# A change to a kernel

A Trainium2 kernel in raw Bass. Each change is traced through the code before it is run; then its result is given, and at the end why.

## The inputs

From the reference program:

~~~python
D_MODEL = 1024
BATCH = 1
SEQ = 512
DEPTH = 2
CHUNK = 64
Q_BLOCK = 128
N_BUCKETS = 32
MAX_DISTANCE = 128
EPS = 1e-6
A_HEADS = D_MODEL // 256
A_QK_DIM = 64
A_V_DIM = 2 * A_QK_DIM
A_WIDTH = A_HEADS * A_V_DIM
CONV_CH = D_MODEL // 2
CONV_WIDTH = 31
EVEN_IN = 3 * A_WIDTH + 2 * CONV_CH
GLA_HEADS = 4
GLA_KEY = D_MODEL // 2
GLA_VAL = D_MODEL
GLA_DK = GLA_KEY // GLA_HEADS
GLA_DV = GLA_VAL // GLA_HEADS
GATE_RANK = 16
GATE_TAU = 16.0
ODD_IN = 2 * GLA_KEY + 2 * GLA_VAL + GATE_RANK
PEER_HEADS = 8
N_KEYS = 128
N_EXPERTS = N_KEYS * N_KEYS
PEER_TOPK = 16
PEER_KEY_DIM = 256
PEER_HALF = PEER_KEY_DIM // 2
TOKEN_BLOCK = 128
kernel_name = "hybrid_diffattn_conformer_gla_peer"
_drawn_inputs = setup_inputs
def setup_inputs(seed: int = 0) -> dict:
    key = jax.random.key(seed)
    ks = iter(jax.random.split(key, 32))
    f32 = jnp.float32
    n_even = (DEPTH + 1) // 2
    n_odd = DEPTH // 2
    def nrm(shape, scale):
        return jax.random.normal(next(ks), shape, f32) * scale
    def gain(shape):
        return 1.0 + nrm(shape, 0.02)
    return {
        "x": nrm((BATCH, SEQ, D_MODEL), 1.0),
        "rel_bias": nrm((N_BUCKETS, A_HEADS), 0.1),
        "ln_mix": gain((DEPTH, D_MODEL)),
        "ln_ffn": gain((DEPTH, D_MODEL)),
        "even_w_in": nrm((n_even, D_MODEL, EVEN_IN), D_MODEL ** -0.5),
        "lam_q1": nrm((n_even, A_QK_DIM), 0.1),
        "lam_k1": nrm((n_even, A_QK_DIM), 0.1),
        "lam_q2": nrm((n_even, A_QK_DIM), 0.1),
        "lam_k2": nrm((n_even, A_QK_DIM), 0.1),
        "subln_g": gain((n_even, A_V_DIM)),
        "conv_w": nrm((n_even, CONV_WIDTH, CONV_CH), CONV_WIDTH ** -0.5),
        "conv_b": nrm((n_even, CONV_CH), 0.02),
        "conv_ln_g": gain((n_even, CONV_CH)),
        "conv_ln_b": nrm((n_even, CONV_CH), 0.02),
        "even_w_out": nrm((n_even, A_WIDTH + CONV_CH, D_MODEL), (A_WIDTH + CONV_CH) ** -0.5),
        "odd_w_in": nrm((n_odd, D_MODEL, ODD_IN), D_MODEL ** -0.5),
        "w_gate2": nrm((n_odd, GATE_RANK, GLA_KEY), GATE_RANK ** -0.5),
        "b_gate2": nrm((n_odd, GLA_KEY), 0.1),
        "gla_norm_g": gain((n_odd, GLA_DV)),
        "odd_w_out": nrm((n_odd, GLA_VAL, D_MODEL), GLA_VAL ** -0.5),
        "peer_w_query": nrm((DEPTH, D_MODEL, PEER_HEADS * PEER_KEY_DIM), D_MODEL ** -0.5),
        "peer_sub_keys": nrm((DEPTH, PEER_HEADS, 2, N_KEYS, PEER_HALF), PEER_HALF ** -0.5),
        "peer_u": nrm((DEPTH, N_EXPERTS, D_MODEL), D_MODEL ** -0.5),
        "peer_v": nrm((DEPTH, N_EXPERTS, D_MODEL), 0.25),
        "ln_final": gain((D_MODEL,)),
    }
def setup_inputs(seed=0):
    import zlib
    import numpy as np
    out = dict(_drawn_inputs(seed))
    spreads = {}
    factors = {'lam_q1': 63.302,
     'conv_ln_g': 2.825,
     'conv_ln_b': 3.035,
     'gla_norm_g': 14.551,
     'ln_final': 8.117,
     'ln_ffn': 3.034,
     'subln_g': 2.951}
    for name, (base, spread) in spreads.items():
        noise = np.random.default_rng([zlib.crc32(name.encode()), seed]).standard_normal(out[name].shape)
        drawn = base * np.exp(spread * noise) if base else spread * noise
        out[name] = __import__('jax').numpy.asarray(drawn.astype(out[name].dtype))
    for name, factor in factors.items():
        out[name] = (out[name] * factor).astype(out[name].dtype)
    return out
~~~

## The kernel

This version passes the check below. Parts that the changes do not touch are left out, as marked.

~~~python
import math
from contextlib import ExitStack
import numpy as np
import concourse.bass as bass
from concourse import mybir
F32 = mybir.dt.float32
BF16 = mybir.dt.bfloat16
U32 = mybir.dt.uint32
ALU = mybir.AluOpType
ACT = mybir.ActivationFunctionType
AX = mybir.AxisListType.X
P = 128
D = 1024
T = 512
KD = D // P
TT = T // P
EPS = 1e-6
HEADS = 4
DV = 128
QK = 64
CT = 4
TAPS = 31
LAM_INIT = 0.8 - 0.6 * math.exp(0.0)
NEG = -1e30
CHUNK = 64
NCH = T // CHUNK
DVG = 256
RANK = 16
TAU = 16.0
PH = 8
TOPK = 16
NK = 128
REL = 640
TPG = 4
NG = NK // TPG
STREAM = 2 * NK
RING = 8
CHK = 32
GT = 1
TD = T - GT * P
DT = TT - GT
NCK = TD // CHK
BT = 8
NB = TD // BT
NBUF = 5
NST = NCK - 2
B0 = NK // 2 + 8
HEAD_DOTS = 9
V_DOTS = 5
HG_GROUP = 5
CAND = 128
C_GAIN = 0
C_SUBG = C_GAIN + 4 * KD
C_CONVW = C_SUBG + 1
C_CONVB = C_CONVW + CT * TAPS
C_LNG = C_CONVB + CT
C_LNB = C_LNG + CT
C_GLAG = C_LNB + CT
C_LAM = C_GLAG + 2
NCOL = C_LAM + 4
K_ID = 0
K_IOTA = K_ID + P
K_SFX = K_IOTA + P
K_ONE = K_SFX + P
K_IND = K_ONE + P
NCONST = K_IND + 2
A_RAW = 0
A_HI = 8192
A_LO = 12288
A_XS = 16384
A_PICK = 20480
A_X = A_PICK + 3 * TT * P
A_GR = A_X + 4096 + 3072 + 256
A_SMALL = A_GR + 2 * TPG * TD
A_RING = A_SMALL + 2176
ARENA = A_RING + NBUF * D
def build(nc, x_d, cols_d, const_d, hot_d, relb_d, wmix_d, wz_d, wg2_d, wq_d, u_d, ur0_d, ur1_d, v0_d, v1_d,
          gffn_d, lnf_d, out_d):
    gate_d = nc.dram_tensor("gate_scratch", [NG, P, NST, TPG * CHK], F32).ap()
    h_d = nc.dram_tensor("h_scratch", [NG, P, TPG * TD], F32).ap()
    ur_d, v_d = (ur0_d, ur1_d), (v0_d, v1_d)
    vr_d = [v.rearrange("n g (q d) -> (n g q) d", q=TPG) for v in v_d]
    skew_d = nc.dram_tensor("skew_scratch", [HEADS, P, REL], F32).ap()
    with ExitStack() as ctx:
        def sb(name, shape, dt=F32):
            return ctx.enter_context(nc.sbuf_tensor(name, shape, dt))
        def sem(name):
            return ctx.enter_context(nc.semaphore(name))
# ... lines 89 to 96 left out
        epsc = sb("epsc", [P, 1])
# ... lines 98 to 107 left out
        nmax = sb("nmax", [P, 16, 2])
# ... lines 109 to 115 left out
        ps = ctx.enter_context(nc.psum_tensor("ps", [P, 8, 512], F32))
        def view(at, *shape):
            n = int(np.prod(shape))
            v = arena[:, at:at + n]
            if len(shape) == 1:
                return v
            names = "abcd"[:len(shape)]
            return v.rearrange(f"p ({' '.join(names)}) -> p {' '.join(names)}", **dict(zip(names[1:], shape[1:])))
        def viewb(at, *shape):
            n = int(np.prod(shape)) // 2
            v = arena[:, at:at + n].bitcast(BF16)
            names = "abcd"[:len(shape)]
            return v.rearrange(f"p ({' '.join(names)}) -> p {' '.join(names)}", **dict(zip(names[1:], shape[1:])))
        ident = const[:, K_ID:K_ID + P]
        iota = const[:, K_IOTA:K_IOTA + P]
        ones = const[:, K_ONE:K_ONE + P]
        raw = [view(A_RAW + 4096 * s, TPG, D) for s in range(2)]
        rawf = [view(A_RAW + 4096 * s, TPG * D) for s in range(2)]
        wblk = [view(A_RAW + 4096 * s, KD, 512) for s in range(2)]
# ... lines 135 to 145 left out
        m_v = view(12288, TT, 512)
        m_up = view(22528, CT, TAPS - 1 + T)
        m_y = view(24704, CT, T)
        m_cat = view(26752, KD, T)
        m_xs = view(26752, TT, D)
        m_bias = view(30848, HEADS, T)
        m_ao = view(32896, TT, 512)
        m_sig = view(32896, CT, T)
        m_sq = view(22528, CT, T)
        m_e = view(34944, 2, 2, 512)
        m_pT = view(36992, 2, 512)
        m_tab = view(34944, HEADS, REL)
        m_std = m_cat[:, 0]
        m_rs = m_cat[:, 1]
        m_junk = view(38016, P)
        m_hot = view(30848, REL)
        m_rbb = view(30848 + REL, HEADS, P)
        g_qT = view(8192, HEADS, T)
        g_k = view(10240, TT, 512)
# ... lines 165 to 235 left out
        tr_free = sem("tr_free")
# ... lines 237 to 244 left out
        cstd_ready = sem("cstd_ready")
        cn_ready = sem("cn_ready")
        conv_out = sem("conv_out")
        l_done = sem("l_done")
        l_read = sem("l_read")
        nm_ready = sem("nm_ready")
# ... lines 251 to 253 left out
        pt_out = sem("pt_out")
        ao_done = sem("ao_done")
        ao_out = sem("ao_out")
# ... lines 257 to 300 left out
        Z_BLOCK = NB0
        U0 = 20
        CONST_DMAS = 16 * 3
# ... lines 304 to 307 left out
        def _(sp):
# ... lines 309 to 314 left out
            def block_load(b):
                if b >= 2:
                    sp.wait_ge(*used_at[b - 2])
                if b == Z_BLOCK:
                    sp.dma_start(wblk[b % 2][:, :, 0:RANK], wz_d).then_inc(w_in[b % 2], 16)
                else:
                    n = b if b < Z_BLOCK else b - 1
                    sp.dma_start(wblk[b % 2], wmix_d[n]).then_inc(w_in[b % 2], 16)
            def peer_loads(L):
                T0, G0 = STREAM * L, 2 * NG * L
# ... lines 325 to 328 left out
                def head_load(h):
                    sp.wait_ge(s_done, h + (PH * L + 1))
                    sp.dma_start(qk_w, wq_d[L, h]).then_inc(wq_in, 16)
                def stream_load(src, g, s):
                    sp.wait_ge(hi_ready, T0 + TPG * (g - 1))
                    sp.wait_ge(lo_ready, T0 + TPG * (g - 1))
                    sp.dma_start(rawf[s], src).then_inc(raw_in[s], 16)
                with sp.Fori(0, PH) as h:
                    head_load(h)
# ... lines 338 to 342 left out
                def gates_load(g, s):
                    sp.dma_start(grf[s], gate_d[g]).then_inc(gh_in[s], 16)
# ... lines 345 to 389 left out
            def gather(L, g):
                n = 2 * P * L + g
                if n >= NBUF:
                    pool.wait_ge(gat_free, n - NBUF + 1)
                if g < P and g % TOPK == 0:
                    pool.wait_ge(eidx_ready, PH * L + g // TOPK + 1)
                at = bass.IndirectOffsetOnAxis(ap=eidx[:, g % P:g % P + 1], axis=0)
                pool.indirect_dma_start(ring[n % NBUF], None, ur_d[L] if g < P else vr_d[L], at).then_inc(gat_in[n % NBUF], 16)
# ... lines 398 to 405 left out
        def _(act):
# ... lines 407 to 414 left out
            def norm(k):
                for tt in range(TT):
                    if k == 0:
                        act.wait_ge(x_in[tt], 16)
                    else:
                        act.wait_ge(x_new, TT * (k - 1) + tt + 1)
                    act.activation((m_xs if k == 0 else xs)[:, tt], x[:, tt], ACT.Square, accum_out=ss[:, tt:tt + 1])
                act.drain()
                act.activation(std[:], ss[:], ACT.Sqrt, bias=epsc[:], scale=1.0 / D).then_inc(norm_std, 1)
            def norm_out(k):
                for kd in range(KD):
                    act.wait_ge(xt_done, KD * k + kd + 1)
                    act.activation(xnT[:, kd], ps[:, kd % 2], ACT.Copy,
                                   scale=cols[:, C_GAIN + KD * k + kd:C_GAIN + KD * k + kd + 1]).then_inc(xt_out, 1)
            unit = [0]
            def unit_out(dst, func=ACT.Copy, scale=1.0, rows=P):
                j = unit[0]
                unit[0] += 1
                act.wait_ge(p_done, j + 1)
                act.activation(dst, ps[0:rows, j % 2], func, scale=scale).then_inc(p_free, 1)
            def mixer0():
                act.wait_ge(prep, 1)
                norm(0)
                act.wait_ge(setup_mm, 1)
                act.activation(lame[:], ps[:, 7, 0:2], ACT.Exp).then_inc(setup_ev, 1)
                norm_out(0)
                for n in range(2):
# ... lines 442 to 444 left out
                        else:
                            unit_out(m_sig[:, 2 * n + c - 2], ACT.Sigmoid)
                for n, dst in enumerate((m_qT, m_kT, m_v)):
                    for c in range(4):
                        unit_out(dst[:, c])
                def exps(u):
                    act.wait_ge(nm_ready, u + 1)
                    n = P * (u // HEADS + 1)
                    for s in range(2):
                        act.activation(m_e[:, u % 2, s, 0:n], m_e[:, u % 2, s, 0:n], ACT.Exp,
                                       bias=nmax[:, u, s:s + 1], accum_out=esum[:, u, s:s + 1]).then_inc(e_ready, 1)
                def evac(u):
                    n = P * (u // HEADS + 1)
                    act.wait_ge(pt_done, u + 1)
                    if u >= 2:
                        act.wait_ge(ao_done, u - 1)
                    act.activation(m_pT[:, u % 2, 0:n], ps[:, 6, 0:n], ACT.Copy).then_inc(pt_out, 1)
                    if u + 1 < 16:
                        exps(u + 1)
                    act.wait_ge(ao_done, u + 1)
                    act.activation(m_ao[:, u // HEADS, (u % HEADS) * DV:(u % HEADS + 1) * DV],
                                   ps[:, 7, (u % 2) * DV:(u % 2 + 1) * DV], ACT.Copy)
                    if u:
                        act.drain()
                    act.activation(m_junk, ps[:, 7, (u % 2) * DV:(u % 2 + 1) * DV], ACT.Square,
                                   accum_out=hss[:, u:u + 1]).then_inc(ao_out, 1)
                exps(0)
                for u in range(16):
                    if u == 1:
                        for ct in range(CT):
                            act.wait_ge(yc_ready, ct + 1)
                            act.activation(m_sq[:, ct], m_y[:, ct], ACT.Square).then_inc(sq_ready, 1)
                    evac(u)
                    if u == 8:
                        act.wait_ge(st_done, 2)
                        act.activation(m_std, ps[:, 1], ACT.Sqrt, bias=epsc[:], scale=1.0 / (CT * P)).then_inc(cstd_ready, 1)
                    if u == 11:
                        for ct in range(CT):
                            act.wait_ge(cn_ready, ct + 1)
                            act.activation(m_cat[:, CT + ct], m_y[:, ct], ACT.Silu, bias=cols[:, C_LNB + ct:C_LNB + ct + 1],
                                           scale=cols[:, C_LNG + ct:C_LNG + ct + 1]).then_inc(conv_out, 1)
                act.drain()
                act.activation(hstd[:], hss[:], ACT.Sqrt, bias=epsc[:], scale=1.0 / DV).then_inc(hstd_ready, 1)
            def mixer1():
                norm(2)
                norm_out(2)
                unit_out(g_z[0:RANK], rows=RANK)
                for tt in range(TT):
                    j = unit[0]
                    unit[0] += 1
                    act.wait_ge(p_done, j + 1)
                    act.activation(g_rl[:, tt], ps[:, j % 2], ACT.Relu, scale=-1.0)
                    act.activation(g_ab[:, tt], ps[:, j % 2], ACT.Abs).then_inc(p_free, 1)
                act.drain()
                act.activation(g_ab, g_ab, ACT.Exp, scale=-1.0)
                act.drain()
                act.activation(g_ab, g_ab, ACT.Ln, bias=1.0).then_inc(lg_abs, 1)
                for h in range(HEADS):
                    unit_out(g_qT[:, h], scale=float(P) ** -0.5)
                for tt in range(TT):
                    unit_out(g_dec[:, tt], ACT.Exp, scale=-1.0 / TAU)
                j = unit[0]
                unit[0] += 1
                act.wait_ge(p_done, j + 1)
                act.activation(dcy[:].rearrange("p h c -> p (h c)"), ps[:, j % 2, 0:HEADS * NCH], ACT.Exp,
                               scale=-1.0 / TAU).then_inc(p_free, 1)
                for tt in range(TT):
                    unit_out(g_k[:, tt])
                for b in range(2):
                    for tt in range(TT):
                        unit_out(g_v[:, tt, b * 512:(b + 1) * 512])
                for b in range(2):
                    for tt in range(TT):
                        unit_out(g_g[:, tt, b * 512:(b + 1) * 512], ACT.Silu)
                for tt in range(TT):
                    act.wait_ge(go_done, tt + 1)
                    for h in range(HEADS):
                        act.activation(g_junk, ps[:, 4 + 2 * (tt % 2) + h // 2, (h % 2) * DVG:(h % 2 + 1) * DVG],
                                       ACT.Square, accum_out=hss[:, tt * HEADS + h:tt * HEADS + h + 1]).then_inc(go_ss, 1)
                        act.drain()
                act.activation(hstd[:], hss[:], ACT.Sqrt, bias=epsc[:], scale=1.0 / DVG).then_inc(hstd_ready, 1)
            def split_hi(n, s, first):
                if first is not None:
                    act.wait_ge(raw_in[s // TPG], first)
                act.wait_ge(tile_used, n + 1)
                act.activation(hi[:, s], raw[s // TPG][:, s % TPG], ACT.Copy).then_inc(hi_ready, 1)
            def peer(L):
                T0, G0 = STREAM * L, 2 * NG * L
                norm(2 * L + 1)
                norm_out(2 * L + 1)
                def ahead(n):
                    split_hi(T0 + n, n % RING, 8 * G0 + 16 * (n // RING + 1) if n % TPG == 0 else None)
                for n in range(TPG):
                    ahead(n)
                def tile(n, between=None):
                    c = n // TPG
                    ahead(n + TPG)
                    if n % TPG == 0:
                        act.wait_ge(h_out[c % 2], 16 * ((NG // 2 - 1) * L + c // 2 + 1))
                    if between:
                        between(n // RING)
                    act.wait_ge(tile_used, T0 + n + 1 + RING)
                    act.activation(hst[c % 2][:, n % TPG], ps[:, n % 2, 0:TD], ACT.Gelu_apprx_tanh).then_inc(gelu_done, 1)
                def h_store(c):
                    act.wait_ge(gelu_done, NK * L + TPG * (c + 1) + 2)
                    act.dma_start(h_d[c], hsf[c % 2]).then_inc(h_out[c % 2], 16)
                def queries_out(h):
                    act.wait_ge(q_done, h + (PH * L + 1))
                    act.activation(qT.rearrange("p a b -> p (a b)"), ps[:, 2:4].rearrange("p a b -> p (a b)"),
                                   ACT.Copy).then_inc(q_out, 1)
                def scores_out(h):
                    act.wait_ge(s_done, h + (PH * L + 2))
                    act.wait_ge(topk_done, h + (PH * L + 1))
                    act.activation(sc.rearrange("p a s n -> p (a s n)"), ps[:, 4:6].rearrange("p a b -> p (a b)"),
                                   ACT.Copy).then_inc(s_out, 1)
                def gates_out(b):
                    c, at = b // 4, 2 + 2 * (b % 2)
                    act.wait_ge(g_built, NB * L + b + 3)
                    if b % 4 == 0:
                        act.wait_ge(g_out[c % 2], 16 * (NST // 2 * L + c // 2 + 1))
                    act.activation(gst[c % 2].rearrange("p g (q t) -> p (g q) t", q=TPG)[:, :, (b % 4) * BT:(b % 4 + 1) * BT],
                                   ps[:, at:at + 2].rearrange("p a (t n) -> p n (a t)", t=4),
                                   ACT.Copy).then_inc(g_read, 1)
                    if b % 4 == 3 and c < NST:
                        act.wait_ge(g_read, NB * L + b + 3)
                        act.dma_start(gate_d[:, :, c].rearrange("g p q -> p g q"), gst[c % 2]).then_inc(g_out[c % 2], 16)
                def high(k):
                    s = k % 2
                    act.wait_ge(cf_ready, NG * L + k + 1)
                    act.wait_ge(tile_used, T0 + NK + TPG * (k + 1))
                    act.activation(chi[s].rearrange("p a b -> p (a b)"), hst[s].rearrange("p a b -> p (a b)"),
                                   ACT.Copy).then_inc(chi_ready, 1)
                for n in range(NK):
                    tile(n, {1: queries_out, 2: scores_out}.get(n % RING) if n < NK // 2 else None)
# ... lines 579 to 582 left out
                    if n == NK // 2 + 3:
                        act.wait_ge(pick_tr, 3 * L + 1)
                        act.activation(pk[:, 0], ps[:, 6, 0:TD], ACT.Copy)
                        act.wait_ge(pick_tr, 3 * L + 2)
                        act.activation(pk[:, 1], ps[:, 5, 0:TD], ACT.Copy).then_inc(pick_i, 1)
                        act.wait_ge(ge_sub, L + 1)
                        act.activation(ex, ex, ACT.Exp).then_inc(ge_exp, 1)
                    if n == NK - 2:
                        high(0)
# ... lines 592 to 606 left out
        def _(dve):
# ... lines 608 to 619 left out
            def norm(k):
                dve.wait_ge(norm_std, k + 1)
                dve.reciprocal(rstd[:], std[:])
                dve.drain()
                for tt in range(TT):
                    dve.tensor_scalar((m_xs if k == 0 else xs)[:, tt], x[:, tt], rstd[:, tt:tt + 1], None, ALU.mult).then_inc(xs_ready, 1)
            outs = [0]
            def project_out(m):
                for dh in range(2):
                    for tt in range(TT):
                        j = outs[0]
                        outs[0] += 1
                        dve.wait_ge(o_done, j + 1)
                        xp = x[:, tt, dh * 512:(dh + 1) * 512]
                        dve.tensor_tensor(xp, xp, ps[:, j % 2], ALU.add).then_inc(o_free, 1)
                        if dh == 1:
                            dve.drain().then_inc(x_new, 1)
            def mixer0():
# ... lines 638 to 643 left out
                for pair in ((0, 1), (2, 3)):
                    for ct in pair:
                        dve.wait_ge(p_free, 4 * (ct // 2) + ct % 2 + 3)
                        u = m_up[:, ct, TAPS - 1:]
                        dve.tensor_tensor(u, u, m_sig[:, ct], ALU.mult)
                    for j in range(TAPS):
                        dve.drain()
                        for ct in pair:
# ... lines 652 to 656 left out
                            else:
                                last = dve.scalar_tensor_tensor(m_y[:, ct], u, w, m_y[:, ct], ALU.mult, ALU.add)
                last.then_inc(conv_done, 1)
                dve.wait_ge(setup_ev, 1)
                dve.scalar_tensor_tensor(nlam[:], lame[:, 1:2], -LAM_INIT, lame[:, 0:1], ALU.add, ALU.subtract)
                dve.wait_ge(bias_in, 16)
                dve.memset(m_bias[0:CHUNK, :, T - CHUNK:T], NEG)
                dve.drain()
                def logits(u):
                    i, h = u // HEADS, u % HEADS
                    n = P * (i + 1)
                    dve.wait_ge(l_done, u + 1)
                    for s in range(2):
                        dve.scalar_tensor_tensor(m_e[:, u % 2, s, 0:n], ps[:, 2 + 2 * (u % 2) + s, 0:n], QK ** -0.5,
                                                 m_bias[:, h, T - n:T], ALU.mult, ALU.add).then_inc(l_read, 1)
                    dve.drain()
                    dve.tensor_reduce(nmax[:, u, :], m_e[:, u % 2, :, 0:n], AX, ALU.max, negate=True).then_inc(nm_ready, 1)
                def combine(u):
                    n = P * (u // HEADS + 1)
                    dve.wait_ge(e_ready, 2 * u + 2)
                    dve.reciprocal(einv[:, u, :], esum[:, u, :])
                    dve.drain()
                    e1, e2 = m_e[:, u % 2, 0, 0:n], m_e[:, u % 2, 1, 0:n]
                    dve.tensor_scalar(e2, e2, einv[:, u, 1:2], nlam[:, 0:1], ALU.mult, ALU.mult)
                    dve.drain()
                    dve.scalar_tensor_tensor(e1, e1, einv[:, u, 0:1], e2, ALU.mult, ALU.add).then_inc(p_ready, 1)
                logits(0)
                for u in range(16):
                    if u == 0:
                        dve.wait_ge(st_done, 1)
                        for ct in range(CT):
                            dve.scalar_tensor_tensor(m_y[:, ct], ps[:, 0], -1.0 / (CT * P), m_y[:, ct],
                                                     ALU.mult, ALU.add).then_inc(yc_ready, 1)
                    combine(u)
                    if u + 1 < 16:
                        if u >= 1:
                            dve.wait_ge(pt_done, u)
                        logits(u + 1)
                    if u == 9:
                        dve.wait_ge(cstd_ready, 1)
                        dve.reciprocal(m_rs, m_std)
                        dve.drain()
                    if u == 10:
                        for ct in range(CT):
                            dve.tensor_tensor(m_y[:, ct], m_y[:, ct], m_rs, ALU.mult).then_inc(cn_ready, 1)
                dve.wait_ge(hstd_ready, 1)
                dve.reciprocal(hrstd[:], hstd[:])
                dve.drain()
                for u in range(16):
                    a = m_ao[:, u // HEADS, (u % HEADS) * DV:(u % HEADS + 1) * DV]
                    dve.tensor_scalar(a, a, hrstd[:, u:u + 1], None, ALU.mult).then_inc(heads_ready, 1)
                for h in range(HEADS):
                    dve.wait_ge(tr_done, h + 1)
                    dve.tensor_scalar(m_cat[:, h], ps[:, 2 + h % 2], subg[:, 0:1], None, ALU.mult).then_inc(tr_free, 1)
                project_out(0)
            def mixer1():
                norm(2)
                dve.wait_ge(lg_abs, 1)
                dve.tensor_tensor(g_nla, g_rl, g_ab, ALU.add).then_inc(nla_ready, 1)
                for tt in range(TT):
                    dve.wait_ge(p_free, U0 + 1 + TT + HEADS + TT + 1 + tt + 1)
                    dve.tensor_tensor(g_k[:, tt], g_k[:, tt], g_dec[:, tt], ALU.mult).then_inc(kdec_ready, 1)
                for c in range(NCH):
                    for h in range(HEADS):
                        n = c * 2 + h // 2
                        dve.wait_ge(kv_done, n + 1)
                        kv = ps[:, 2 + n % 2, (h % 2) * DVG:(h % 2 + 1) * DVG]
                        if c == 0:
                            dve.tensor_copy(g_st[:, c, h], kv).then_inc(st_ready, 1)
                        else:
                            dve.wait_ge(st_ready, HEADS * (c - 1) + h + 1)
                            dve.scalar_tensor_tensor(g_st[:, c, h], g_st[:, c - 1, h], dcy[:, h, c:c + 1], kv,
                                                     ALU.mult, ALU.add).then_inc(st_ready, 1)
                for tt in range(TT):
                    dve.wait_ge(go_ss, HEADS * (tt + 1))
                    dve.wait_ge(p_free, U0 + 1 + TT + HEADS + TT + 1 + TT + 2 * TT + 2 * TT)
                    for b in range(2):
                        g = g_g[:, tt, b * 512:(b + 1) * 512]
                        dve.tensor_tensor(g, g, ps[:, 4 + 2 * (tt % 2) + b], ALU.mult).then_inc(go_out, 1)
                dve.wait_ge(hstd_ready, 2)
                dve.reciprocal(hrstd[:], hstd[:])
                dve.drain()
                for tt in range(TT):
                    for h in range(HEADS):
                        g = g_g[:, tt, h * DVG:(h + 1) * DVG]
                        dve.tensor_scalar(g, g, hrstd[:, tt * HEADS + h:tt * HEADS + h + 1], None,
                                          ALU.mult).then_inc(heads_ready, 1)
                for kd in range(KD):
                    dve.wait_ge(tr_done, HEADS + kd + 1)
                    dve.tensor_scalar(g_oT[:, kd], ps[:, 2 + kd % 2], cols[:, C_GLAG + kd % 2:C_GLAG + kd % 2 + 1], None,
                                      ALU.mult).then_inc(tr_free, 1)
                project_out(1)
            def split_lo(n, s, first):
                if first is not None:
                    dve.wait_ge(raw_in[s // TPG], first)
                dve.wait_ge(hi_ready, n + 1)
                dve.tensor_tensor(lo[:, s], raw[s // TPG][:, s % TPG], hi[:, s], ALU.subtract).then_inc(lo_ready, 1)
            def peer(L):
# ... lines 755 to 761 left out
                def ahead(n):
                    split_lo(T0 + n, n % RING, 8 * G0 + 16 * (n // RING + 1) if n % TPG == 0 else None)
# ... lines 764 to 769 left out
                def taken_in():
                    n = 2 * P * L + taken[0]
                    taken[0] += 1
                    dve.wait_ge(gat_in[n % NBUF], 16 * (n // NBUF + 1))
                    return ring[n % NBUF], (n % P)
                def dots(count):
                    for _ in range(count):
                        if taken[0] < P:
                            row, g = taken_in()
                            dve.tensor_tensor_reduce(row, row, xg, 1.0, 0.0, ALU.mult, ALU.add,
                                                     hg[:, g:g + 1]).then_inc(gat_free, 1)
                            if taken[0] == P:
                                dve.drain().then_inc(hg_ready, 1)
                def sums(count):
                    for _ in range(count):
                        if taken[0] < 2 * P:
                            row, g = taken_in()
                            dve.scalar_tensor_tensor(x[:, 0], row, cf[:, g:g + 1], x[:, 0], ALU.mult, ALU.add).then_inc(gat_free, 1)
                            dve.drain()
# ... lines 789 to 886 left out
                def along(k, b):
                    v = pk[:, k, b * BT:(b + 1) * BT].rearrange("p (a c) -> p a c", c=2)
                    return v.unsqueeze(2).to_broadcast([P, BT // 2, P, 2])
                def hots(b):
                    hot = [oh[:, k, b % 2].rearrange("p (a n c) -> p a n c", n=P, c=2) for k in range(3)]
                    every = iota_2[:].unsqueeze(1).to_broadcast([P, BT // 2, P, 2])
                    dve.wait_ge(g_built, NB * L + b + 1)
                    dve.tensor_tensor(hot[1], every, along(1, b), ALU.is_equal)
                    dve.tensor_tensor(hot[0], every, along(0, b), ALU.is_equal)
                    dve.drain()
                    dve.tensor_tensor(hot[2], hot[1], along(3, b), ALU.mult)
                    dve.tensor_tensor(hot[1], hot[1], along(2, b), ALU.mult).then_inc(oh_ready, 1)
                def scale(k):
                    s, g = k % 2, (k + NG - 2) % NG
                    if k < 2:
# ... lines 902 to 911 left out
                def low(k):
                    dve.wait_ge(chi_ready, NG * L + k + 1)
                    dve.tensor_tensor(clo[k % 2], hst[k % 2], chi[k % 2], ALU.subtract).then_inc(clo_ready, 1)
# ... lines 915 to 962 left out
        def _(pe):
# ... lines 964 to 968 left out
            def norm(k):
                for kd in range(KD):
                    if kd >= 2:
                        pe.wait_ge(xt_out, KD * k + kd - 1)
                    for tt in range(TT):
                        if kd == 0:
                            pe.wait_ge(xs_ready, TT * k + tt + 1)
                        last = pe.transpose(ps[:, kd % 2, tt * P:(tt + 1) * P], (m_xs if k == 0 else xs)[:, tt, kd * P:(kd + 1) * P], ident)
                    last.then_inc(xt_done, 1)
                pe.wait_ge(xt_out, KD * (k + 1))
            def arrived(b):
                pe.wait_ge(w_in[b % 2], 16 * (b // 2 + 1))
            def unit_bank():
                j = unit[0]
                unit[0] += 1
                if j >= 2:
                    pe.wait_ge(p_free, j - 1)
                return ps[:, j % 2]
            def by_columns(b, c, cols_of=P):
                arrived(b)
                bank = unit_bank()
                at = slice(c * P, c * P + cols_of)
                for kd in range(KD):
                    last = pe.matmul(bank[0:cols_of], wblk[b % 2][:, kd, at], xnT[:, kd], start=kd == 0, stop=kd == KD - 1)
                last.then_inc(p_done, 1)
            def by_tokens(b, tt):
                arrived(b)
                bank = unit_bank()
                at = slice(tt * P, (tt + 1) * P)
                for kd in range(KD):
                    last = pe.matmul(bank, xnT[:, kd, at], wblk[b % 2][:, kd], start=kd == 0, stop=kd == KD - 1)
                last.then_inc(p_done, 1)
            def project_out(b0, src, order):
                for dh in range(2):
                    b = b0 + dh
                    arrived(b)
                    for tt in range(TT):
                        j = outs[0]
                        outs[0] += 1
                        if j >= 2:
                            pe.wait_ge(o_free, j - 1)
                        at = slice(tt * P, (tt + 1) * P)
                        for n, (kd, done, count) in enumerate(order):
                            if dh == 0 and tt == 0:
                                pe.wait_ge(done, count)
                            last = pe.matmul(ps[:, j % 2], src[:, kd, at], wblk[b % 2][:, kd], start=n == 0, stop=n == KD - 1)
                        last.then_inc(o_done, 1)
            def mixer0():
                pe.wait_ge(prep, 1)
                pe.matmul(ps[:, 7, 0:2], ones[0:QK], lamp[:], start=True, stop=True).then_inc(setup_mm, 1)
                pe.wait_ge(hot_in, 16)
                for h in range(HEADS):
                    if h >= 2:
                        pe.wait_ge(tab_ready, h - 1)
                    pe.matmul(ps[:, 2 + 2 * (h % 2)], m_rbb[0:32, h], m_hot[0:32, 0:512], start=True, stop=True)
                    pe.matmul(ps[:, 3 + 2 * (h % 2), 0:REL - 512], m_rbb[0:32, h], m_hot[0:32, 512:REL],
                              start=True, stop=True).then_inc(setup_mm, 1)
                norm(0)
                for b in range(4):
# ... lines 1028 to 1031 left out
                pe.wait_ge(p_free, U0)
                def logits(u):
                    i, h = u // HEADS, u % HEADS
                    n = P * (i + 1)
                    if u >= 2:
                        pe.wait_ge(l_read, 2 * (u - 1))
                    for s in range(2):
                        at = slice(s * QK, (s + 1) * QK)
                        last = pe.matmul(ps[:, 2 + 2 * (u % 2) + s, 0:n], m_qT[at, h, i * P:(i + 1) * P], m_kT[at, h, 0:n],
                                         start=True, stop=True)
                    last.then_inc(l_done, 1)
                def values(u):
                    i, h = u // HEADS, u % HEADS
                    pe.wait_ge(p_ready, u + 1)
                    if u >= 1:
                        pe.wait_ge(pt_out, u)
                    for k in range(i + 1):
                        last = pe.transpose(ps[:, 6, k * P:(k + 1) * P], m_e[:, u % 2, 0, k * P:(k + 1) * P], ident)
                    last.then_inc(pt_done, 1)
                    pe.wait_ge(pt_out, u + 1)
                    if u >= 2:
                        pe.wait_ge(ao_out, u - 1)
                    for k in range(i + 1):
                        last = pe.matmul(ps[:, 7, (u % 2) * DV:(u % 2 + 1) * DV], m_pT[:, u % 2, k * P:(k + 1) * P],
                                         m_v[:, k, h * DV:(h + 1) * DV], start=k == 0, stop=k == i)
                    last.then_inc(ao_done, 1)
                logits(0)
                pe.wait_ge(conv_done, 1)
                for ct in range(CT):
                    last = pe.matmul(ps[:, 0], ones, m_y[:, ct], start=ct == 0, stop=ct == CT - 1)
                last.then_inc(st_done, 1)
                for u in range(16):
                    if u + 1 < 16:
                        logits(u + 1)
                    values(u)
                    if u == 2:
                        pe.wait_ge(sq_ready, CT)
                        for ct in range(CT):
                            last = pe.matmul(ps[:, 1], ones, m_sq[:, ct], start=ct == 0, stop=ct == CT - 1)
                        last.then_inc(st_done, 1)
                for h in range(HEADS):
                    for tt in range(TT):
                        pe.wait_ge(heads_ready, HEADS * tt + h + 1)
                        if h >= 2 and tt == 0:
                            pe.wait_ge(tr_free, h - 1)
                        last = pe.transpose(ps[:, 2 + h % 2, tt * P:(tt + 1) * P], m_ao[:, tt, h * DV:(h + 1) * DV], ident)
                    last.then_inc(tr_done, 1)
                project_out(5, m_cat, [(CT + ct, conv_out, ct + 1) for ct in range(CT)]
                            + [(h, tr_free, h + 1) for h in range(HEADS)])
            def mixer1():
                norm(2)
                b = Z_BLOCK
                pe.wait_ge(pool_prep, 2)
                by_columns(b, 0, RANK)
                pe.wait_ge(p_free, unit[0])
                pe.wait_ge(wg2_in, 16)
                for tt in range(TT):
                    bank = unit_bank()
                    pe.matmul(bank, g_z[0:RANK + 1, tt * P:(tt + 1) * P], g_w2[0:RANK + 1], start=True, stop=True).then_inc(p_done, 1)
                b += 1
                for h in range(HEADS):
                    by_columns(b, h)
                pe.wait_ge(nla_ready, 1)
                for tt in range(TT):
                    bank = unit_bank()
                    pe.matmul(bank, const[:, K_SFX:K_SFX + P], g_nla[:, tt], start=True, stop=True).then_inc(p_done, 1)
                bank = unit_bank()
                for h in range(HEADS):
                    for tt in range(TT):
                        last = pe.matmul(bank[:, h * NCH + 2 * tt:h * NCH + 2 * tt + 2], g_nla[:, tt, h * P:(h + 1) * P],
                                         const[:, K_IND:K_IND + 2], start=True, stop=True)
                last.then_inc(p_done, 1)
                for _ in range(5):
                    b += 1
                    for tt in range(TT):
                        by_tokens(b, tt)
                pe.wait_ge(p_free, unit[0])
                pe.wait_ge(kdec_ready, TT)
                for c in range(NCH):
                    at = slice((c % 2) * CHUNK, (c % 2 + 1) * CHUNK)
                    for hp in range(2):
                        n = 2 * c + hp
                        if n >= 2:
                            pe.wait_ge(st_ready, 2 * (n - 1))
                        for h in (2 * hp, 2 * hp + 1):
                            last = pe.matmul(ps[:, 2 + n % 2, (h % 2) * DVG:(h % 2 + 1) * DVG],
                                             g_k[at, c // 2, h * P:(h + 1) * P], g_v[at, c // 2, h * DVG:(h + 1) * DVG],
                                             start=True, stop=True)
                        last.then_inc(kv_done, 1)
                for tt in range(TT):
                    pe.wait_ge(st_ready, HEADS * 2 * (tt + 1))
                    if tt >= 2:
                        pe.wait_ge(go_out, 2 * (tt - 1))
                    for h in range(HEADS):
                        for c in range(2):
                            at = slice(c * CHUNK, (c + 1) * CHUNK)
                            last = pe.matmul(ps[at, 4 + 2 * (tt % 2) + h // 2, (h % 2) * DVG:(h % 2 + 1) * DVG],
                                             g_qT[:, h, tt * P + c * CHUNK:tt * P + (c + 1) * CHUNK], g_st[:, 2 * tt + c, h],
                                             start=True, stop=True)
                    last.then_inc(go_done, 1)
                for kd in range(KD):
                    for tt in range(TT):
                        pe.wait_ge(heads_ready, 16 + HEADS * tt + kd // 2 + 1)
                        if kd >= 2 and tt == 0:
                            pe.wait_ge(tr_free, HEADS + kd - 1)
                        last = pe.transpose(ps[:, 2 + kd % 2, tt * P:(tt + 1) * P], g_g[:, tt, kd * P:(kd + 1) * P], ident)
                    last.then_inc(tr_done, 1)
                project_out(b + 1, g_oT, [(kd, tr_free, HEADS + kd + 1) for kd in range(KD)])
# ... lines 1140 to 1187 left out
                def batch(first, b):
                    n = first + (NB * L + b)
                    pe.wait_ge(oh_ready, n + 1)
                    pe.wait_ge(g_read, n + 1)
                    hot = [oh[:, k, b % 2].rearrange("p (a n c) -> p a n c", n=P, c=2) for k in range(3)]
                    for t in range(BT):
                        g = ps[:, 2 + 2 * (b % 2) + t // 4, (t % 4) * P:(t % 4 + 1) * P]
                        first, high, low = [k[:, t // 2, :, t % 2] for k in hot]
                        pe.matmul(g, first, high, start=True, stop=False)
                        last = pe.matmul(g, first, low, start=False, stop=True)
                    last.then_inc(g_built, 1)
# ... lines 1199 to 1234 left out
def kernel(**inputs):
    import concourse.bacc as bacc
    from concourse.bass_utils import run_bass_kernel_spmd
    def arr(name):
        return np.ascontiguousarray(inputs[name])
    f32 = np.float32
    def by_partition(v):
        return v.reshape(-1, P).T
    def blocks(w):
        return w.reshape(KD, P, -1, 512).transpose(2, 1, 0, 3)
# ... lines 1245 to 1255 left out
    const = np.concatenate([
        np.eye(P), np.tile(np.arange(P), (P, 1)), (s > t) & (s // CHUNK == t // CHUNK), np.ones((P, P)),
# ... lines 1258 to 1279 left out
    for name, a in dict(x=arr("x")[0], cols=cols, const=const, hot=hot, relb=arr("rel_bias"), wmix=wmix, wz=wz,
# ... lines 1281 to 1284 left out
        aps.append(nc.dram_tensor(f"in_{name}", a.shape, mybir.dt.from_np(a.dtype), kind="ExternalInput").ap())
    aps.append(nc.dram_tensor("out_y", (T, D), F32, kind="ExternalOutput").ap())
# ... lines 1287 to 1290 left out
~~~

## The check

Each version is built for the chip and then run in the instruction-level simulator with its race detector on. The run must end, and the outputs must be finite and agree with the reference within bounds. A version can fail by a data race, a semaphore race, a deadlock, NaN or inf, wrong values, a read of memory that it has not written, or a refusal by the build. The simulator fills memory that was never written with NaN and refuses most reads of bytes that still belong to an earlier tile.

## Change 1, to the kernel above

~~~diff
--- before.py
+++ after.py
@@ -152,7 +152,7 @@
         m_ao = view(32896, TT, 512)
         m_sig = view(32896, CT, T)
         m_sq = view(22528, CT, T)
-        m_e = view(34944, 2, 2, 512)
+        m_e = [view(at, 2, 512) for at in (34944, 35968, 38144)]
         m_pT = view(36992, 2, 512)
         m_tab = view(34944, HEADS, REL)
         m_std = m_cat[:, 0]
@@ -451,7 +451,7 @@
                     act.wait_ge(nm_ready, u + 1)
                     n = P * (u // HEADS + 1)
                     for s in range(2):
-                        act.activation(m_e[:, u % 2, s, 0:n], m_e[:, u % 2, s, 0:n], ACT.Exp,
+                        act.activation(m_e[u % 3][:, s, 0:n], m_e[u % 3][:, s, 0:n], ACT.Exp,
                                        bias=nmax[:, u, s:s + 1], accum_out=esum[:, u, s:s + 1]).then_inc(e_ready, 1)
                 def evac(u):
                     n = P * (u // HEADS + 1)
@@ -459,14 +459,13 @@
                     if u >= 2:
                         act.wait_ge(ao_done, u - 1)
                     act.activation(m_pT[:, u % 2, 0:n], ps[:, 6, 0:n], ACT.Copy).then_inc(pt_out, 1)
-                    if u + 1 < 16:
-                        exps(u + 1)
+                def values_out(u):
                     act.wait_ge(ao_done, u + 1)
                     act.activation(m_ao[:, u // HEADS, (u % HEADS) * DV:(u % HEADS + 1) * DV],
-                                   ps[:, 7, (u % 2) * DV:(u % 2 + 1) * DV], ACT.Copy)
+                                   ps[:, 7 - 6 * (u % 2), 0:DV], ACT.Copy)
                     if u:
                         act.drain()
-                    act.activation(m_junk, ps[:, 7, (u % 2) * DV:(u % 2 + 1) * DV], ACT.Square,
+                    act.activation(m_junk, ps[:, 7 - 6 * (u % 2), 0:DV], ACT.Square,
                                    accum_out=hss[:, u:u + 1]).then_inc(ao_out, 1)
                 exps(0)
                 for u in range(16):
@@ -474,15 +473,20 @@
                         for ct in range(CT):
                             act.wait_ge(yc_ready, ct + 1)
                             act.activation(m_sq[:, ct], m_y[:, ct], ACT.Square).then_inc(sq_ready, 1)
+                    if u + 1 < 16:
+                        exps(u + 1)
                     evac(u)
+                    if u:
+                        values_out(u - 1)
                     if u == 8:
                         act.wait_ge(st_done, 2)
-                        act.activation(m_std, ps[:, 1], ACT.Sqrt, bias=epsc[:], scale=1.0 / (CT * P)).then_inc(cstd_ready, 1)
+                        act.activation(m_std, ps[:, 0], ACT.Sqrt, bias=epsc[:], scale=1.0 / (CT * P)).then_inc(cstd_ready, 1)
                     if u == 11:
                         for ct in range(CT):
                             act.wait_ge(cn_ready, ct + 1)
                             act.activation(m_cat[:, CT + ct], m_y[:, ct], ACT.Silu, bias=cols[:, C_LNB + ct:C_LNB + ct + 1],
                                            scale=cols[:, C_LNG + ct:C_LNG + ct + 1]).then_inc(conv_out, 1)
+                values_out(15)
                 act.drain()
                 act.activation(hstd[:], hss[:], ACT.Sqrt, bias=epsc[:], scale=1.0 / DV).then_inc(hstd_ready, 1)
             def mixer1():
@@ -667,20 +671,21 @@
                     n = P * (i + 1)
                     dve.wait_ge(l_done, u + 1)
                     for s in range(2):
-                        dve.scalar_tensor_tensor(m_e[:, u % 2, s, 0:n], ps[:, 2 + 2 * (u % 2) + s, 0:n], QK ** -0.5,
+                        dve.scalar_tensor_tensor(m_e[u % 3][:, s, 0:n], ps[:, 2 + 2 * (u % 2) + s, 0:n], QK ** -0.5,
                                                  m_bias[:, h, T - n:T], ALU.mult, ALU.add).then_inc(l_read, 1)
                     dve.drain()
-                    dve.tensor_reduce(nmax[:, u, :], m_e[:, u % 2, :, 0:n], AX, ALU.max, negate=True).then_inc(nm_ready, 1)
+                    dve.tensor_reduce(nmax[:, u, :], m_e[u % 3][:, :, 0:n], AX, ALU.max, negate=True).then_inc(nm_ready, 1)
                 def combine(u):
                     n = P * (u // HEADS + 1)
                     dve.wait_ge(e_ready, 2 * u + 2)
                     dve.reciprocal(einv[:, u, :], esum[:, u, :])
                     dve.drain()
-                    e1, e2 = m_e[:, u % 2, 0, 0:n], m_e[:, u % 2, 1, 0:n]
+                    e1, e2 = m_e[u % 3][:, 0, 0:n], m_e[u % 3][:, 1, 0:n]
                     dve.tensor_scalar(e2, e2, einv[:, u, 1:2], nlam[:, 0:1], ALU.mult, ALU.mult)
                     dve.drain()
                     dve.scalar_tensor_tensor(e1, e1, einv[:, u, 0:1], e2, ALU.mult, ALU.add).then_inc(p_ready, 1)
                 logits(0)
+                logits(1)
                 for u in range(16):
                     if u == 0:
                         dve.wait_ge(st_done, 1)
@@ -688,10 +693,10 @@
                             dve.scalar_tensor_tensor(m_y[:, ct], ps[:, 0], -1.0 / (CT * P), m_y[:, ct],
                                                      ALU.mult, ALU.add).then_inc(yc_ready, 1)
                     combine(u)
-                    if u + 1 < 16:
+                    if u + 2 < 16:
                         if u >= 1:
                             dve.wait_ge(pt_done, u)
-                        logits(u + 1)
+                        logits(u + 2)
                     if u == 9:
                         dve.wait_ge(cstd_ready, 1)
                         dve.reciprocal(m_rs, m_std)
@@ -998,7 +1003,7 @@
                 for kd in range(KD):
                     last = pe.matmul(bank, xnT[:, kd, at], wblk[b % 2][:, kd], start=kd == 0, stop=kd == KD - 1)
                 last.then_inc(p_done, 1)
-            def project_out(b0, src, order):
+            def project_out(b0, src, order, begun=0):
                 for dh in range(2):
                     b = b0 + dh
                     arrived(b)
@@ -1009,6 +1014,8 @@
                             pe.wait_ge(o_free, j - 1)
                         at = slice(tt * P, (tt + 1) * P)
                         for n, (kd, done, count) in enumerate(order):
+                            if dh == 0 and tt < 2 and n < begun:
+                                continue
                             if dh == 0 and tt == 0:
                                 pe.wait_ge(done, count)
                             last = pe.matmul(ps[:, j % 2], src[:, kd, at], wblk[b % 2][:, kd], start=n == 0, stop=n == KD - 1)
@@ -1040,35 +1047,50 @@
                         last = pe.matmul(ps[:, 2 + 2 * (u % 2) + s, 0:n], m_qT[at, h, i * P:(i + 1) * P], m_kT[at, h, 0:n],
                                          start=True, stop=True)
                     last.then_inc(l_done, 1)
-                def values(u):
-                    i, h = u // HEADS, u % HEADS
+                def turn(u):
+                    i = u // HEADS
                     pe.wait_ge(p_ready, u + 1)
                     if u >= 1:
                         pe.wait_ge(pt_out, u)
                     for k in range(i + 1):
-                        last = pe.transpose(ps[:, 6, k * P:(k + 1) * P], m_e[:, u % 2, 0, k * P:(k + 1) * P], ident)
+                        last = pe.transpose(ps[:, 6, k * P:(k + 1) * P], m_e[u % 3][:, 0, k * P:(k + 1) * P], ident)
                     last.then_inc(pt_done, 1)
+                def values(u):
+                    i, h = u // HEADS, u % HEADS
                     pe.wait_ge(pt_out, u + 1)
                     if u >= 2:
                         pe.wait_ge(ao_out, u - 1)
                     for k in range(i + 1):
-                        last = pe.matmul(ps[:, 7, (u % 2) * DV:(u % 2 + 1) * DV], m_pT[:, u % 2, k * P:(k + 1) * P],
+                        last = pe.matmul(ps[:, 7 - 6 * (u % 2), 0:DV], m_pT[:, u % 2, k * P:(k + 1) * P],
                                          m_v[:, k, h * DV:(h + 1) * DV], start=k == 0, stop=k == i)
                     last.then_inc(ao_done, 1)
                 logits(0)
+                logits(1)
                 pe.wait_ge(conv_done, 1)
                 for ct in range(CT):
                     last = pe.matmul(ps[:, 0], ones, m_y[:, ct], start=ct == 0, stop=ct == CT - 1)
                 last.then_inc(st_done, 1)
+                logits(2)
                 for u in range(16):
-                    if u + 1 < 16:
-                        logits(u + 1)
-                    values(u)
+                    turn(u)
+                    if u:
+                        values(u - 1)
+                    if u + 3 < 16:
+                        logits(u + 3)
                     if u == 2:
                         pe.wait_ge(sq_ready, CT)
                         for ct in range(CT):
-                            last = pe.matmul(ps[:, 1], ones, m_sq[:, ct], start=ct == 0, stop=ct == CT - 1)
+                            last = pe.matmul(ps[:, 0], ones, m_sq[:, ct], start=ct == 0, stop=ct == CT - 1)
                         last.then_inc(st_done, 1)
+                values(15)
+                arrived(5)
+                for tt in range(2):
+                    if tt == 1:
+                        pe.wait_ge(ao_out, 16)
+                    for ct in range(CT):
+                        if tt == 0:
+                            pe.wait_ge(conv_out, ct + 1)
+                        pe.matmul(ps[:, tt], m_cat[:, CT + ct, tt * P:(tt + 1) * P], wblk[1][:, CT + ct], start=ct == 0, stop=False)
                 for h in range(HEADS):
                     for tt in range(TT):
                         pe.wait_ge(heads_ready, HEADS * tt + h + 1)
@@ -1077,7 +1099,7 @@
                         last = pe.transpose(ps[:, 2 + h % 2, tt * P:(tt + 1) * P], m_ao[:, tt, h * DV:(h + 1) * DV], ident)
                     last.then_inc(tr_done, 1)
                 project_out(5, m_cat, [(CT + ct, conv_out, ct + 1) for ct in range(CT)]
-                            + [(h, tr_free, h + 1) for h in range(HEADS)])
+                            + [(h, tr_free, h + 1) for h in range(HEADS)], begun=CT)
             def mixer1():
                 norm(2)
                 b = Z_BLOCK
~~~

### Trace

1. The hunks in order.
 - `m_e` changes from one `(2, 2, 512)` view to three `(2, 512)` views at 34944, 35968 and 38144.
 - ACT `exps` indexes `m_e[u % 3]`.
 - `evac` loses `exps(u + 1)`. Its tail becomes `values_out(u)`, which reads `ps[:, 7 - 6 * (u % 2), 0:DV]`.
 - The ACT loop runs `exps(u+1)`, `evac(u)`, `values_out(u-1)`, and `values_out(15)` after the loop. The conv variance is read from bank 0 instead of bank 1.
 - DVE `logits`/`combine` use three slots. `logits(1)` is hoisted and the loop runs `logits(u + 2)`.
 - `project_out` on PE gains `begun`.
 - PE `values` splits into `turn` and `values`. Logits run up to three ahead, the variance goes to bank 0, and the conv half of the output projection starts early in banks 0 and 1.

2. Does the third slot fit, and on free bytes? A_X = 20480 + 1536 = 22016. A_GR = 22016 + 7424 = 29440. With TD = 384, A_SMALL = 29440 + 3072 = 32512, A_RING = 34688 and ARENA = 34688 + 5120 = 39808. Slots cover 34944–35968, 35968–36992 and 38144–39168. `m_pT` is 36992–38016 and `m_junk` 38016–38144. `m_tab` ends at 37504, and `m_sig` ends at 34944. The printed mixer views leave 38144–39168 free. The ring also covers it, but its gathers wait on `eidx_ready`, set in a later phase. A few view lines are left out. No overlap appears.

3. Is slot 1 free when DVE runs `logits(1)` early? It overlaps `m_tab`, whose data feeds the bias. DVE passes `bias_in` 16 before `logits(0)`, so `logits(1)` sits behind the same wait.

4. Are banks 4 and 5 free when PE issues `logits(1)` ahead of `conv_done`? The setup matmul for h=3 used them, and the DVE lines reading them are left out. The printed PE waits reach only `tab_ready` 2, covering h=0 and 1. The h=2 read of banks 2 and 3 must already be ordered before `logits(0)` by some later DVE event such as `xs_ready`. Whether that event also follows h=3 depends on unprinted lines; nothing shown puts an event between the two.

5. Are logits banks reused safely? PE `logits(u)` waits `l_read` 2(u−1). For u=2 that is 2, so DVE has read banks 2 and 3 for u=0. For u=3 it is 4, for u=15 it is 28, covering units 0 to 13. Each wait covers the bank's previous unit u−2. Both `l_read` increments come from DVE.

6. Are `m_e` slots reused safely? DVE writes `logits(u+2)` into (u+2)%3 = (u−1)%3 after `dve.wait_ge(pt_done, u)`. At u=1, unit 3 takes slot 0 after `pt_done` 1, which is turn(0). At u=13, unit 15 takes slot 0, last held by 12, after `pt_done` 13. At u=0, unit 2 takes the fresh slot 2. ACT's in-place exponentials on the old unit were waited for by `combine`. Every reader is covered.

7. Could the deeper pipeline deadlock?
 - Start: PE issues logits 0 and 1, DVE answers both and ACT does exps(0). PE passes `conv_done`, gives `st_done` 1 and issues logits(2) on `l_read` 2. DVE centres `m_y`, combines 0 and does logits(2). ACT's exps(1) needs `nm_ready` 2, already produced before `st_done`. turn(0) gives `pt_done` 1, then evac(0). PE logits(3) needs `l_read` 4, available.
 - u=1: ACT squares after `yc_ready`, exps(2) needs `nm_ready` 3 from DVE trip 0. turn(1) needs `pt_out` 1, values(0) needs `pt_out` 1, and logits(4) needs `l_read` 6, from trip 0. values_out(0) follows `ao_done` 1.
 - u=2: PE waits `sq_ready` 4, given in ACT trip 1 before its exps(2).
 - u=8: exps(9) needs DVE trip 7. values_out(7) needs values(7), issued after turn(8), which needs combine(8) and `pt_out` 8. DVE trip 9 waits for `cstd_ready` only after combine(9) and logits(11); exps(9) precedes the ACT square root.
 - u=11: ACT waits `cn_ready`, given at the end of DVE trip 10.
 - u=15: evac(15), values_out(14), PE values(15) on `pt_out` 16 and `ao_out` 14, values_out(15) on `ao_done` 16.
 Each wait points to an earlier step, so no cycle forms.

8. Is `m_pT` or bank 6 overwritten early? evac(u) waits `ao_done` u−1, so values(u−2) has read its slot. turn(u) waits `pt_out` u, so evac(u−1) has read bank 6. At u=15 those are `ao_done` 14 and `pt_out` 15.

9. Bank 7 or 1 for values: values(u) waits `ao_out` u−1, which covers values_out(u−2). At u=3, `ao_out` 2 covers unit 1 in bank 1. Units 0 and 1 start after `p_free` U0 = 20 (8 gate/conv units plus 12 q, k, v), so bank 1 was evacuated; bank 7's setup value was read earlier on ACT. The old variance use of bank 1 has moved away. For `m_junk`, `act.drain()` still precedes each later Square.

10. Bank 0 now holds both conv statistics. The second `start=True` follows `sq_ready` 4, each following `yc_ready`, given once DVE has read the sum. `st_done` 2 therefore cannot arrive before DVE's wait for 1 is past. ACT reads bank 0 after `st_done` 2.

11. The early projection. `arrived(5)` waits `w_in[1]` 48; `project_out(5, …)` made the same wait, and `used_at` is not printed. Bank 0 is written after `conv_out` 1, which follows `cn_ready`, hence `cstd_ready`: the variance read is over. Bank 1 waits `ao_out` 16, whose Square follows a drain behind the Copy. The transposes between go to banks 2 and 3, so their cleared written-bits do not touch these groups (the Trainium skill's PSUM page limits a clear to its own bank). In `project_out`, n=0..3 are skipped for dh=0, tt<2. n=4..7 run with `start=False` on the same `wblk[1]` and stop at n=7. tt=2 and 3 run all eight, after `o_free` 1 and 2. The skipped waits are only the `conv_out` ones, made earlier. mixer1 keeps `begun=0`.

12. Operands: fp32 matmul slices of 128 and 512 columns fit one bank; `[P, 2, n]` for the reduce is legal. `hstd` still follows values_out(15) and a drain.

13. Weighing: no printed line yields a fault. The riskiest new access is the partial projection sum in bank 1, closed by `pe.wait_ge(ao_out, 16)`. The residue is the unprinted table setup before `logits(1)` and unseen arena views. A pass is expected.

Verdict before the run: it passes the check (chance of passing: 88 in 100).

### Result

The version passed the check. It also gave the right result on a Trainium2 chip.

## Why change 1 passed

A near version failed with a data race:

~~~text
PsumBankConflict: PSUM bank conflict (core 0): PE WRITE(ps) and the earlier Activation READ(ps) both use PSUM bank 7, partitions 0-31, and nothing orders them: the earlier instruction is Activation instruction #52 and engine PE is only synchronized with Activation instructions through #50.
Prior Instruction I-2602 : ACT Activation out=[dt.float32@arena_set+38016:[[39808, 128], [1, 128]], dt.float32@hss_set:[[16, 128], [1, 1]]] in=[dt.float32@ps_set+3584:[[4096, 128], [1, 128]], 0, 1, 0] func=ActivationFunctionType.Square  update:S[ao_out]++1
[cut]
~~~

From that version to this one:

~~~diff
--- before.py
+++ after.py
@@ -463,8 +463,8 @@
                     act.wait_ge(ao_done, u + 1)
                     act.activation(m_ao[:, u // HEADS, (u % HEADS) * DV:(u % HEADS + 1) * DV],
-                                   ps[:, 7, (u % 2) * DV:(u % 2 + 1) * DV], ACT.Copy)
+                                   ps[:, 7 - 6 * (u % 2), 0:DV], ACT.Copy)
                     if u:
                         act.drain()
-                    act.activation(m_junk, ps[:, 7, (u % 2) * DV:(u % 2 + 1) * DV], ACT.Square,
+                    act.activation(m_junk, ps[:, 7 - 6 * (u % 2), 0:DV], ACT.Square,
                                    accum_out=hss[:, u:u + 1]).then_inc(ao_out, 1)
                 exps(0)
@@ -481,5 +481,5 @@
                     if u == 8:
                         act.wait_ge(st_done, 2)
-                        act.activation(m_std, ps[:, 1], ACT.Sqrt, bias=epsc[:], scale=1.0 / (CT * P)).then_inc(cstd_ready, 1)
+                        act.activation(m_std, ps[:, 0], ACT.Sqrt, bias=epsc[:], scale=1.0 / (CT * P)).then_inc(cstd_ready, 1)
                     if u == 11:
                         for ct in range(CT):
@@ -1062,5 +1062,5 @@
                         pe.wait_ge(ao_out, u - 1)
                     for k in range(i + 1):
-                        last = pe.matmul(ps[:, 7, (u % 2) * DV:(u % 2 + 1) * DV], m_pT[:, u % 2, k * P:(k + 1) * P],
+                        last = pe.matmul(ps[:, 7 - 6 * (u % 2), 0:DV], m_pT[:, u % 2, k * P:(k + 1) * P],
                                          m_v[:, k, h * DV:(h + 1) * DV], start=k == 0, stop=k == i)
                     last.then_inc(ao_done, 1)
@@ -1081,9 +1081,11 @@
                         pe.wait_ge(sq_ready, CT)
                         for ct in range(CT):
-                            last = pe.matmul(ps[:, 1], ones, m_sq[:, ct], start=ct == 0, stop=ct == CT - 1)
+                            last = pe.matmul(ps[:, 0], ones, m_sq[:, ct], start=ct == 0, stop=ct == CT - 1)
                         last.then_inc(st_done, 1)
                 values(15)
                 arrived(5)
                 for tt in range(2):
+                    if tt == 1:
+                        pe.wait_ge(ao_out, 16)
                     for ct in range(CT):
                         if tt == 0:
~~~

The easiest place to break was unit u's value matmul against ACT's read of unit u−1. The Trainium skill's PSUM page gives the rule: two engines must not touch one bank and quadrant at once, even at disjoint columns.

The original kernel kept both units in bank 7. It was safe because `evac(u-1)` issued its Copy and Square before `evac(u)` raised `pt_out`, and PE waited `pt_out` u+1. The change moves the reads into `values_out(u-1)`, after `evac(u)`, so `pt_out` no longer covers them. `pe.wait_ge(ao_out, u - 1)` covers only unit u−2.

The near version kept `ps[:, 7, (u % 2) * DV:(u % 2 + 1) * DV]`. Its message names a Square reading `ps_set+3584` (7 × 512, columns 0–127) into the start of `hss`, so unit 0. It is ACT #52, and PE is ordered only through #50. By the code these are likely `evac(1)`'s Copy (#50), then `values_out(0)`'s Copy and Square; the PE write is likely `values(1)`.

`ps[:, 7 - 6 * (u % 2), 0:DV]` puts neighbours in banks 7 and 1, so each bank's last user is u−2, exactly what `ao_out` covers. Bank 1 is then busy, so the variance moves to bank 0, and the early projection waits `ao_out` 16 because unit 15 ends in bank 1.

The trace in hindsight. The forecast was right. Step 9 decided it: `ao_out` u−1 covers `values_out(u−2)`, the last user of the same bank. Step 11 closed the bank 1 projection with `ao_out` 16. Step 9 did not spell out that unit u−1 is unordered and needs the other bank.

Steps 2 and 4 rested partly on left-out lines, and step 11 left `used_at` open. The result settles those doubts for this build: the simulator reported no race from the hoisted `logits(1)` in banks 4 and 5, and none over the third `m_e` slot. The chip run separately gave the right result.

To carry over. When a read of a PSUM bank is moved later on its engine, check which semaphore still orders the other engine's next write to that whole bank, not just to those columns. If the remaining wait covers only the unit two back, giving neighbouring units different banks is one cure (a wait that also covers the unit before is another), and each other user of the newly taken bank needs its own check.
